# A change to a kernel

A Trainium2 kernel in raw Bass. Each change is traced through the code before it is run; then its result is given, and at the end why.

## The inputs

From the reference program:

~~~python
D_MODEL = 1024
BATCH = 1
SEQ = 1024
DEPTH = 1
PLE_DIM = 256
BRANCH_WIDTH = D_MODEL // 2
HEAD_DIM = 128
RET_HEADS = BRANCH_WIDTH // HEAD_DIM
GDN_HEADS = BRANCH_WIDTH // HEAD_DIM
LRU_WIDTH = BRANCH_WIDTH
LRU_BLOCKS = 8
LRU_C = 8.0
CONV_WIDTH = 4
CHUNK = 64
N_BRANCHES = 3
ROPE_BASE = 10000.0
N_EXPERTS = 64
TOP_K = 8
N_GROUPS = 8
TOPK_GROUPS = 4
EXPERT_FF = 256
SHARED_FF = 256
ROUTED_SCALE = 2.5
MOE_BLOCK = 256
LN_EPS = 1e-5
DN_ALPHA = (2 * DEPTH) ** 0.25
DN_BETA = (8 * DEPTH) ** -0.25
IN_SPLITS = (BRANCH_WIDTH, BRANCH_WIDTH, BRANCH_WIDTH, BRANCH_WIDTH,
             3 * BRANCH_WIDTH, BRANCH_WIDTH, GDN_HEADS, GDN_HEADS,
             LRU_WIDTH, LRU_WIDTH,
             N_BRANCHES * D_MODEL)
D_IN = sum(IN_SPLITS)
kernel_name = 'hybrid_ret_gdn_rglru_moe_deepnorm'
~~~

The reference program's inputs, by name, type and shape:

~~~text
x: float32 [1, 1024, 1024]
p: float32 [1, 1, 1024, 256]
ln_in_g: float32 [1024]
ln_in_b: float32 [1024]
w_in: float32 [1, 1024, 8200]
b_in: float32 [1, 8200]
ret_norm_g: float32 [1, 512]
ret_norm_b: float32 [1, 512]
gdn_conv_w: float32 [1, 4, 1536]
gdn_a_log: float32 [1, 4]
gdn_dt_bias: float32 [1, 4]
gdn_norm_g: float32 [1, 128]
lru_conv_w: float32 [1, 4, 512]
lru_conv_b: float32 [1, 512]
lru_w_r: float32 [1, 8, 64, 64]
lru_b_r: float32 [1, 512]
lru_w_i: float32 [1, 8, 64, 64]
lru_b_i: float32 [1, 512]
lru_lambda: float32 [1, 512]
w_branch: float32 [1, 3, 512, 1024]
w_out: float32 [1, 1024, 1024]
ln1_g: float32 [1, 1024]
ln1_b: float32 [1, 1024]
router_w: float32 [1, 1024, 64]
router_b: float32 [1, 64]
exp_w_gu: float32 [1, 64, 1024, 512]
exp_w_down: float32 [1, 64, 256, 1024]
sh_w_gu: float32 [1, 1024, 512]
sh_w_down: float32 [1, 256, 1024]
ple_w_e: float32 [1, 256, 1024]
ple_w_g: float32 [1, 1024, 1024]
ple_b_g: float32 [1, 1024]
ln2_g: float32 [1, 1024]
ln2_b: float32 [1, 1024]
~~~

## The kernel

This version passes the check below. Parts that the changes do not touch are left out, as marked.

~~~python
import math
from contextlib import ExitStack
import numpy as np
import concourse.bass as bass
from concourse import mybir
F32 = mybir.dt.float32
I32 = mybir.dt.int32
ALU = mybir.AluOpType
ACT = mybir.ActivationFunctionType
AX = mybir.AxisListType
P = 128
SEQ = 1024
D = 1024
NT = SEQ // P
KD = D // P
# ... lines 16 to 20 left out
NE = 64
FF = 256
OVB = NE
NBLK = 2 * NE + OVB
RING = 5
PADR = 2 * P
QD = D // 4
QC = QD // 32
# ... lines 29 to 55 left out
CONSTS = {}
def rank_rows(r):
    for last, rows in ((2, 216), (4, 192), (8, 176), (12, 168), (16, 160), (20, 152), (25, 144), (34, 136)):
# ... lines 59 to 68 left out
PLACES = place_order()
# ... lines 70 to 128 left out
def build(nc, a, out):
    ctx = ExitStack()
    with ctx:
# ... lines 132 to 136 left out
        PS = ctx.enter_context(nc.psum_tensor("banks", [P, 8, 512], F32))
        h_d = nc.dram_tensor("h_scratch", (P, NT, D), F32).ap()
        gb_d = nc.dram_tensor("row_scratch", (2 * NT * H, P), F32).ap()
        hx_d = nc.dram_tensor("hx_scratch", (SEQ + PADR, D), F32).ap()
        hp_d = nc.dram_tensor("hp_scratch", (SEQ + PADR, D), F32).ap()
        gt_d = nc.dram_tensor("gt_scratch", (SEQ + PADR, NE), F32).ap()
# ... lines 143 to 160 left out
        ident = const("ident")
        nhalf = carve(64)
        upper = const("upper")
# ... lines 164 to 196 left out
            def take(n):
                at[0] += n
                assert at[0] <= end, (at[0], end)
                return A[:, at[0] - n:at[0]]
# ... lines 201 to 222 left out
        take = lay(top[0], top[0] + CH * SEQ)
# ... lines 224 to 295 left out
        def ret_sync(sp):
# ... lines 297 to 307 left out
            for i in range(2):
                pads = slice(SEQ + i * P, SEQ + (i + 1) * P)
                sp.dma_start(hx_d[pads, :], zero).then_inc(pads_in, 16)
                sp.dma_start(hp_d[pads, :], zero).then_inc(pads_in, 16)
                sp.dma_start(acc_d[pads, :], zero).then_inc(pads_in, 16)
                sp.dma_start(gt_d[pads, :], zero[:, 0:NE]).then_inc(pads_in, 16)
# ... lines 314 to 329 left out
        def ret_tensor(pe):
# ... lines 331 to 345 left out
            nc.tensor.transpose(PS[:, 0, 0:2 * KD], gb16, ident[0:2 * KD, 0:2 * KD]).then_inc(a_gbt, 1)
# ... lines 347 to 465 left out
        def ret_scalar(act):
            act.dma_start(ident, a["consts"][:, 0:P]).then_inc(a_id, 16)
# ... lines 468 to 470 left out
            nc.scalar.activation(gb_col, PS[:, 0, 0:2 * KD], ACT.Copy).then_inc(a_gbt, 1)
# ... lines 472 to 509 left out
            def turned(t):
# ... lines 511 to 514 left out
                nc.scalar.activation(qTs, PS[:, 2, :], ACT.Copy).then_inc(r_qT, 1)
                act.wait_ge(r_tk, t + 1)
                nc.scalar.activation(kTs, PS[:, 3, :], ACT.Copy).then_inc(r_kT, 1)
# ... lines 518 to 856 left out
        S = [X[:, i, :] for i in range(2)]
# ... lines 858 to 952 left out
        def gdn_tensor(pe):
# ... lines 954 to 1026 left out
            nc.tensor.transpose(PS[0:2 * NT * H, 2, P:2 * P], row_cols, ident).then_inc(p_rt, 1)
# ... lines 1028 to 1044 left out
            def key_products(t):
                ts = slice(t * P, (t + 1) * P)
# ... lines 1047 to 1102 left out
            def turn(i):
# ... lines 1104 to 1107 left out
                for hh in range(H):
                    last = nc.tensor.transpose(hd(PS[:, i % 2, :], hh), hd(X[:, t, :], hh), ident)
# ... lines 1110 to 1125 left out
            def out_rows(t):
# ... lines 1127 to 1129 left out
                for hh in range(H):
                    last = nc.tensor.transpose(hd(PS[:, 7, :], hh), hd(on[t % 2], hh), ident)
# ... lines 1132 to 1134 left out
            for t in range(NT):
                ts = slice(t * P, (t + 1) * P)
# ... lines 1137 to 1157 left out
                for hh in range(H):
                    last = nc.tensor.matmul(hd(PS[:, bank, :], hh), raw[:, 8 + hh, ts], hd(vnew[t % 2], hh), start=True, stop=(t == 0))
                    if t:
                        last = nc.tensor.matmul(hd(PS[:, bank, :], hh), raw[:, hh, ts], hd(S[t % 2], hh), start=False, stop=True)
# ... lines 1162 to 1169 left out
        def gdn_scalar(act):
# ... lines 1171 to 1175 left out
            def first_copied(u):
# ... lines 1177 to 1180 left out
                nc.scalar.activation(raw[:, 2 * u, 3 + HALF:3 + SEQ], PS[:, q_bank(Q_AT + 7 * u), :], ACT.Copy).then_inc(r_cb, 1)
            def first_tap(n):
# ... lines 1183 to 1191 left out
                nc.scalar.activation(raw[:, c, 0:3], col("b_qkv", c).broadcast_to([P, 3]), ACT.Copy, scale=-1.0)
# ... lines 1193 to 1207 left out
            def lru_rates(c):
# ... lines 1209 to 1212 left out
                for i in range(4):
                    g, half = i // 2, i % 2
                    act.wait_ge(l_gate, 4 * c + i + 1)
                    nc.scalar.activation((rg, ig)[g][:, half * HALF:(half + 1) * HALF], PS[:, 4 + i, :],
                                         ACT.Sigmoid, bias=col(("lru_br", "lru_bi")[g], c)).then_inc(l_gev, 1)
# ... lines 1218 to 1245 left out
            nc.scalar.activation(by_tile(beta), gba[:, :, 0:H], ACT.Sigmoid).then_inc(g_act, 1)
# ... lines 1247 to 1257 left out
            nc.scalar.activation(row_sb, PS[0:2 * NT * H, 2, P:2 * P], ACT.Copy).then_inc(p_rs, 1)
# ... lines 1259 to 1273 left out
            def turned(i):
                act.wait_ge(i_T, i - BY_BLOCK + 1)
                nc.scalar.activation(Xt[:, i % NT, :], PS[:, i % 2, :], ACT.Copy).then_inc(i_Td, 1)
            for i in range(NT, LEVELS * NT + 2):
                if i < LEVELS * NT:
# ... lines 1279 to 1283 left out
                    if i < (LEVELS - 1) * NT:
                        nc.scalar.activation(Pm[i % 2][:, 0:HB], PS[:, 2 + i % 2, 0:HB], ACT.Copy).then_inc(i_Pc, 1)
                    else:
                        nc.scalar.activation(Pm[i % 2][HP:P, 0:H * HP], PS[HP:P, 2 + i % 2, 0:H * HP], ACT.Copy).then_inc(i_Pc, 1)
                if BY_BLOCK <= i - 2 < (LEVELS - 1) * NT:
                    turned(i - 2)
            def w_rows(t):
# ... lines 1291 to 1293 left out
                nc.scalar.activation(nwT[t % 2], PS[:, 2, :], ACT.Copy).then_inc(c_wTc, 1)
            act.wait_ge(p_qd, NT)
            w_rows(0)
            for t in range(NT):
# ... lines 1298 to 1300 left out
                nc.scalar.activation(vnew[t % 2], PS[:, 3, :], ACT.Copy).then_inc(c_vnc, 1)
# ... lines 1302 to 1307 left out
        def gdn_vector(v):
# ... lines 1309 to 1318 left out
            link(nc.vector.tensor_scalar(negm, upper, -1.0, 1e30, ALU.add, ALU.mult))
# ... lines 1320 to 1347 left out
            def q_added(u, o):
                if o == 1:
                    q_add(u, 1, 1, q_out(u, 0, 0), q_out(u, 0, 1))
                elif o == 2:
                    q_add(u, 2, 1, q_u, q_out(u, 0, 1))
                elif o == 3:
                    q_add(u, 3, 3, q_out(u, 0, 1), q_u)
                elif o == 4:
                    q_add(u, 4, 3, q_out(u, 1, 0), q_u)
                    q_add(u, 4, 4, q_out(u, 1, 1), q_out(u, 0, 1))
                elif o == 5:
# ... lines 1359 to 1513 left out
            for i in range(NT, LEVELS * NT):
# ... lines 1515 to 1520 left out
                elif s == LEVELS - 2:
# ... lines 1522 to 1565 left out
        def gdn_gpsimd(pool):
# ... lines 1567 to 1603 left out
            for t in range(NT):
                ts = slice(t * H, (t + 1) * H)
# ... lines 1606 to 1608 left out
                nc.gpsimd.tensor_tensor(rs[:, 0:H], ss[:, 0:H], rq2[:, ts], ALU.mult).then_inc(c_rs, 1)
# ... lines 1610 to 1614 left out
                nc.gpsimd.tensor_tensor(rs[:, 0:H], rs[:, 0:H], rq[:, ts], ALU.mult).then_inc(c_rs, 1)
# ... lines 1616 to 1625 left out
        take = lay(CONSTS["level"][0], CONSTS["ranks"][0])
# ... lines 1627 to 1632 left out
        take = lay(M_W0 + M_SLOT, G_Y)
# ... lines 1634 to 1686 left out
        def mix_tensor(pe):
            S1, S2, S3, S4 = WS
            T1, T2, T3, T4 = TS
            for i in range(UNITS):
# ... lines 1691 to 1715 left out
                elif i % PAIRS == 0:
# ... lines 1717 to 1730 left out
        def mix_scalar(act):
# ... lines 1732 to 1735 left out
            for i in range(UNITS):
# ... lines 1737 to 1744 left out
                nc.scalar.activation(sg[0, 1], PS[:, 7 * i % 4, :], ACT.Copy).then_inc(m_act, 1)
                for q, (c, half) in enumerate(BLOCKS):
                    act.wait_ge(m_dve, 7 * i + (2, 4, 6, 7)[q])
                    nc.scalar.activation(sg[c, half], sg[c, half], ACT.Sigmoid,
                                         bias=col("b_mg", ORDER[i // PAIRS] * KD + i % PAIRS * 2 + c)).then_inc(m_act, 1)
                act.wait_ge(m_b, 7 * i + 1)
                nc.scalar.activation(br[0, 1], PS[:, 4 + 7 * i % 4, :], ACT.Copy).then_inc(m_bc, 1)
# ... lines 1752 to 1870 left out
        with nc.Block() as block:
            @block.sync
# ... lines 1873 to 1876 left out
            @block.tensor
# ... lines 1878 to 1881 left out
            @block.scalar
# ... lines 1883 to 1886 left out
            @block.vector
# ... lines 1888 to 1891 left out
            @block.gpsimd
            def _(pool):
                ret_gpsimd(pool)
                gdn_gpsimd(pool)
                mix_gpsimd(pool)
            AC, R2 = after_mT, after_mT + NT * D
            R3, R3_END = O_W, ARENA - 540
            take = lay(R3_END, ARENA)
# ... lines 1900 to 1906 stand in the diff
            g_row, b_row = take(D), take(D)
            st = take(NT * 12).rearrange("p (t j s) -> p t j s", t=NT, j=2)
            mv = take(NT * 2).rearrange("p (t s) -> p t s", t=NT)
            rstd = take(NT)
            wr = take(KD * NE).rearrange("p (k e) -> p k e", k=KD)
# ... lines 1912 to 1914 left out
            E_GU = R2 + 3264
# ... lines 1916 to 1955 left out
            GU, DN = KD * 2 * FF, 2 * D
            NS = NE - 1
# ... lines 1958 to 1964 left out
            xg_spill, gt_spill, yo_spill = rows_at(D), rows_at(NE), rows_at(D)
            quad_i = rows_at(4 * P).bitcast(I32)
            X_SIZE = KD * 224
            assert 8 * rank_rows(0) <= 2 * D and rank_rows(0) <= 224
            xT = [carve(X_SIZE, R3 + 2048 + i * X_SIZE) for i in range(2)]
# ... lines 1970 to 1974 left out
            gate_spill = take(2)[:, 0:1]
            i_row, o_row = (take(2).bitcast(I32)[:, 0:1] for _ in range(2))
# ... lines 1977 to 2005 left out
            f_gu, f_sl, f_up, f_hid, f_dn, f_acc, f_tp, f_pT, f_em, f_sg, f_pr, f_chain, f_sl2, f_slq, f_stp, f_int = (
# ... lines 2007 to 2012 left out
            (x_gate, x_xt, x_xa, x_xv, x_g, x_u, x_sl, x_hid, x_dn, x_ya, x_yv, x_out) = (sem("x_" + n) for n in (
                "gate", "xt", "xa", "xv", "g", "u", "sl", "hid", "dn", "ya", "yv", "out"))
            (s_w, s_idx, s_in, s_gate, s_xt, s_xe, s_gu, s_sl, s_hid, s_dn, s_y, s_out) = (sem("s_" + n) for n in (
                "w", "idx", "in", "gate", "xt", "xe", "gu", "sl", "hid", "dn", "y", "out"))
            x_ht, x_hc = sem("x_hid_turned"), sem("x_hid_columns")
            x_clean = sem("x_clean")
            KEPT = 2 * PU + 2
            t_hT = carve(KD * 2 * P, CONSTS["level"][0]).rearrange("p (k s) -> p k s", k=KD)
            t_pT = carve(2 * 2 * P, CONSTS["level"][0] + KD * 2 * P).rearrange("p (f s) -> p f s", f=2)
            assert CONSTS["level"][0] + (KD + 2) * 2 * P <= CONSTS["ranks"][0]
            t_wg = carve(KD * HALF, E_GU).rearrange("p (k n) -> p k n", k=KD)
            t_we = carve(2 * HALF, E_GU + GU).rearrange("p (f n) -> p f n", f=2)
            t_bg = carve(HALF, E_GU + GU + 2 * HALF)[0:1, :]
            t_y = [carve(HALF, base + i * HALF) for i in range(2)]
# ... lines 2027 to 2045 left out
            def more(r):
                return place_rows(r) - P
            def groups(r):
                return -(-more(r) // 32)
            def width(r):
                return P + 32 * groups(r)
            def landed(r, second):
                return sum(16 * ((groups(q) if second else 4) + 1) for q in range(r % 2, r + 1, 2) if more(q) or not second)
            def chunks(r):
                return sum(2 if more(q) else 1 for q in range(r))
            def pair(r):
                return 2 * (r % 3)
            def singles(r):
                return sum(not more(q) for q in range(r))
            def table(eng, ap, i, most):
                return eng.value_load(ap[0:1, bass.ds(i, 1)], min_val=0, max_val=most)
            def n_spills(eng):
                return eng.value_load(spills[0:1, 0:1], min_val=1, max_val=OVB)
            def by_k(ap, n):
                return ap[:, 0:KD * n].rearrange("p (k n) -> p k n", k=KD)
            def by_f(ap, n):
                return ap[:, 0:2 * n].rearrange("p (f n) -> p f n", f=2)
            def bank4(b, n):
                return PS[:, b, 0:4 * n].rearrange("p (k n) -> p k n", k=4)
            def bank2(b, n):
                return PS[:, b, 0:2 * n].rearrange("p (f n) -> p f n", f=2)
            @block.sync
            def _(sp):
# ... lines 2074 to 2102 left out
                sp.dma_start(hx_d[0:SEQ, :].rearrange("(t p) d -> p t d", p=P), h).then_inc(o_st, 16)
                sp.wait_ge(e_g, 1)
                sp.dma_start(gt_d[0:SEQ, :].rearrange("(t p) e -> p t e", p=P),
# ... lines 2106 to 2108 left out
                def gate_up_in(r):
                    e = table(sp, rank_e, r, NE - 1)
                    if r == 0:
                        sp.wait_ge(f_dn, 2 * NT)
                    elif r == 1:
                        sp.wait_ge(f_p7, 7 * PPAIRS)
                    elif r < RING:
                        sp.wait_ge(f_p7, 7 * PU)
                        if r >= 3:
                            sp.wait_ge(f_sg, KEPT)
                    else:
                        sp.wait_ge(x_u, r - RING + 1)
                    sp.dma_start(two_rows(gu[r % RING]), gu_v[bass.ds(e, 1)].rearrange("a p c two n -> p (a c) (two n)")).then_inc(x_wg[r % RING], 16)
                def down_in(r):
                    e = table(sp, rank_e, r, NE - 1)
                    if 0 < r < RING:
                        sp.wait_ge(f_st[r - 1], 32)
                    elif r:
                        sp.wait_ge(x_dn, chunks(r - RING + 1))
                    sp.dma_start(dn[r % RING], dn_v[bass.ds(e, 1)].rearrange("a p f n -> p (a f) n")).then_inc(x_wd[r % RING], 16)
# ... lines 2129 to 2138 left out
                sp.dma_start(spill_f[0:OVB, :], slot_v[P:NBLK, :]).then_inc(f_sl2, 16)
# ... lines 2140 to 2146 left out
                for r in range(3, NS):
# ... lines 2148 to 2150 left out
                sp.wait_ge(x_u, NS - RING + 1)
                sp.dma_start(n_g, row("ln2_g", 0, D)).then_inc(n_par, 16)
                sp.dma_start(n_b, row("ln2_b", 0, D)).then_inc(n_par, 16)
                sp.wait_ge(x_u, NS - RING + 2)
                sp.wait_ge(x_dn, chunks(NS - RING + 2))
                n = n_spills(sp)
                with sp.Fori(0, n) as j:
                    e = table(sp, spill_e, j, NE - 1)
                    sp.wait_ge(s_dn, j + 1)
                    sp.dma_start(two_rows(gu[RING - 1]), gu_v[bass.ds(e, 1)].rearrange("a p c two n -> p (a c) (two n)")).then_inc(s_w, 16)
                    sp.dma_start(dn[RING - 1], dn_v[bass.ds(e, 1)].rearrange("a p f n -> p (a f) n")).then_inc(s_w, 16)
                sp.wait_ge(x_u, NS - 2)
                sp.wait_ge(x_dn, chunks(NS - 2))
                sp.dma_start(t_we, a["ple_w_e"].rearrange("(f p) n -> p f n", p=P)[:, :, HALF:D]).then_inc(f_wg, 16)
                sp.dma_start(t_bg, a["ple_b_g"][HALF:D].rearrange("(a n) -> a n", a=1)).then_inc(f_wg, 16)
                sp.dma_start(t_wg, wg_v[:, :, HALF:D]).then_inc(f_wg, 16)
# ... lines 2167 to 2175 left out
            @block.tensor
            def _(pe):
                def turn_tile(t):
                    pe.wait_ge(o_n, t + 1)
                    for j in range(2):
# ... lines 2181 to 2183 left out
                        for c in range(4):
                            k = 4 * j + c
                            last = nc.tensor.transpose(PS[:, i % 2, c * P:(c + 1) * P], h[:, t, k * P:(k + 1) * P], ident)
# ... lines 2187 to 2274 left out
                nc.tensor.matmul(PS[:, 2, 0:NE], e_col[0:NE, 1:2].broadcast_to([NE, P]), ident[0:NE, 0:NE], start=True, stop=True)
                nc.tensor.matmul(PS[:, 2, NE:2 * NE], e_col[0:NE, 2:3].broadcast_to([NE, P]), ident[0:NE, 0:NE],
# ... lines 2277 to 2281 left out
                nc.tensor.matmul(PS[0:1, 3, 2 * P:3 * P], e_col[:, 3:4], ident, start=True, stop=True).then_inc(e_rows, 1)
                pe.wait_ge(f_p, 16)
                pe.wait_ge(f_up, 3)
                for t in range(0, NT, 2):
                    if t >= 4:
                        pe.wait_ge(f_pT, t // 2 - 1)
                    for c in range(4):
                        tt, f = t + c // 2, c % 2
                        last = nc.tensor.transpose(PS[:, 4 + (t // 2) % 2, c * P:(c + 1) * P], pt[:, tt, f * P:(f + 1) * P], ident)
# ... lines 2291 to 2302 left out
                def gate_product(g, idx, x, w):
# ... lines 2304 to 2306 left out
                    elif n >= 2:
# ... lines 2308 to 2319 left out
                def slots_turned():
                    pe.wait_ge(f_sl2, 32)
                    pe.wait_ge(f_slq, 1)
                    nc.tensor.transpose(PS[:, 0, 0:P], slot_f, ident)
                    nc.tensor.transpose(PS[:, 0, P:NBLK], spill_f[0:OVB, :], ident[0:OVB, 0:OVB])
                    for g in range(4):
                        last = nc.tensor.matmul(PS[:, 1, g * P:(g + 1) * P],
                                                slot_q[:, g * P:(g + 1) * P], ident, start=True, stop=True)
# ... lines 2328 to 2380 left out
                def hidden(r):
# ... lines 2382 to 2385 left out
                    pe.wait_ge(x_xt, chunks(r + 1))
                    if r >= 3:
                        pe.wait_ge(x_hid, r - 2)
                        pe.wait_ge(x_ya, chunks(r - 2))
                        pe.wait_ge(x_yv, chunks(r - 2))
                    x = by_k(xT[r % 2], width(r))
                    if more(r):
# ... lines 2393 to 2396 left out
                        last = nc.tensor.matmul(PS[:, pair(r), :], x[:, k, :], gu[r % RING][:, k, :],
                                                start=(k == 0), stop=(k == KD - 1))
                    last.then_inc(x_u, 1)
                def hidden_columns(r):
                    pe.wait_ge(x_hid, r + 1)
# ... lines 2402 to 2407 stand in the diff
                for r in range(NS):
# ... lines 2409 to 2418 stand in the diff
                        pe.wait_ge(x_hc, singles(r) + 1)
                    pe.wait_ge(x_wd[r % RING], 16 * (r // RING) + 16)
                    if r:
                        pe.wait_ge(x_ya, chunks(r - 1) + 1)
                        pe.wait_ge(x_yv, chunks(r - 1) + 1)
# ... lines 2424 to 2429 stand in the diff
                        down_two(dn[r % RING], by_f(hidT[r % 2], n), more(r), pair(r)).then_inc(x_dn, 1)
                    elif more(r):
# ... lines 2432 to 2445 stand in the diff
                    pe.wait_ge(x_ya, chunks(NS - 1))
# ... lines 2447 to 2452 stand in the diff
                    pe.wait_ge(s_y, 2 * j + 2)
# ... lines 2454 to 2467 stand in the diff
                def first_copied(i):
                    if i == 0:
                        act.wait_ge(m_acc, 4 * UNITS)
                    else:
                        act.wait_ge(o_res, 11 * (i - 1) + 7)
                    act.wait_ge(o_job, 7 * i + 1)
                    nc.scalar.activation(o_sum, PS[:, 4 + 7 * i % 4, :], ACT.Copy).then_inc(o_u, 1)
                first_copied(0)
                first_copied(1)
                for i in range(2 * NT):
# ... lines 2478 to 2481 left out
                    nc.scalar.activation(hT[:, 4 * j:4 * j + 4, t * P:(t + 1) * P],
                                         PS[:, i % 2, :].rearrange("p (c s) -> p c s", c=4), ACT.Copy).then_inc(o_hT, 1)
                    if j:
# ... lines 2485 to 2487 left out
                        for e in range(2):
                            perm = nc.scalar.activation(hp[t % 2].rearrange("p (q c e j) -> p q c e j", q=4, c=QC // 2, e=2)[:, :, :, e, :],
                                                        h[:, t, :].rearrange("p (c q j e) -> p q c j e", q=4, c=QC // 2, e=2)[:, :, :, :, e],
                                                        ACT.Copy)
                        perm.then_inc(o_perm, 1)
                act.wait_ge(e_lg, NT)
                nc.scalar.activation(sc, PS[:, 2, :], ACT.Sigmoid).then_inc(e_sc, 1)
                for q in range(4):
# ... lines 2496 to 2501 left out
                    nc.scalar.activation(up[q % 2], PS[:, 5 + 2 * (q % 2), :], ACT.Copy).then_inc(f_up, 1)
                for i in range(NT // 2):
                    act.wait_ge(f_tp, i + 1)
                    nc.scalar.activation(pT[:, :, 2 * i * P:(2 * i + 2) * P].rearrange("p f (t s) -> p t f s", t=2),
                                         PS[:, 4 + i % 2, :].rearrange("p (t f s) -> p t f s", t=2, f=2),
                                         ACT.Copy).then_inc(f_pT, 1)
                for g in range(PU):
                    for half in range(2):
                        act.wait_ge(f_ad, 9 * g + 8 + half)
                        nc.scalar.activation(pg[g % 2][half], pg[g % 2][half], ACT.Sigmoid).then_inc(f_sg, 1)
                act.wait_ge(f_p7, 7 * PU)
                act.wait_ge(f_em, 2 * PU)
                nc.scalar.activation(t_hT, hT[:, :, LATE * P:SEQ], ACT.Copy).then_inc(f_sg, 1)
                nc.scalar.activation(t_pT, pT[:, :, LATE * P:SEQ], ACT.Copy).then_inc(f_sg, 1)
                def y_half(r, out, gate, n, c, bank):
                    act.wait_ge(x_gate, c + 1)
                    if r >= 2:
                        act.wait_ge(x_out, 16 * chunks(r - 1))
                    act.wait_ge(x_dn, c + 1)
                    last = nc.scalar.activation(out[r % 2][0:n, 0:HALF], PS[0:n, bank, :], ACT.Copy, scale=gate[r % 2][0:n, :])
                    if n <= 32:
                        last = nc.scalar.activation(out[r % 2][0:n, HALF:2 * HALF], PS[64:64 + n, bank, :], ACT.Copy,
                                                    scale=gate[r % 2][0:n, :])
                    last.then_inc(x_ya, 1)
                def outputs(r):
# ... lines 2527 to 2532 stand in the diff
                        act.wait_ge(x_g, r + 1 - singles(r))
                    else:
                        act.wait_ge(x_u, r + 1)
                    if r >= 2:
# ... lines 2537 to 2562 stand in the diff
                    if t == LATE - 2:
                        late_gate(1)
                    if t < LATE:
                        act.wait_ge(n_in[t], 16)
                    else:
# ... lines 2568 to 2570 left out
                    nc.scalar.activation(n_junk[0], acc[:, t, :], ACT.Copy, scale=-1.0 / D, accum_out=n_neg[:, t:t + 1]).then_inc(n_mean, 1)
# ... lines 2572 to 2574 left out
            @block.vector
            def _(v):
                link = chained(v, o_chain)
                o_u2 = br_v
                def out_weight_sum(x):
# ... lines 2580 to 2582 left out
                    elif x == 2:
# ... lines 2584 to 2586 left out
                    elif x == 3:
# ... lines 2588 to 2591 left out
                def out_token_sum(i, x):
# ... lines 2593 to 2595 left out
                    elif x == 2:
                        v.wait_ge(o_t, 4 * i + 1)
                        nc.vector.tensor_tensor(dst, mixed(i, 1, 1), mixed_sum(i, 1), ALU.subtract).then_inc(o_t, 1)
                    elif x == 3:
# ... lines 2600 to 2603 left out
                def out_ops(i, at):
# ... lines 2605 to 2619 left out
                    elif idx == 2:
                        ready(1)
                        nc.vector.tensor_tensor(hs(0, 0), hs(0, 0), ps, ALU.add).then_inc(o_res, 1)
                    elif idx == 1:
# ... lines 2624 to 2626 left out
                    elif idx == 3:
# ... lines 2628 to 2671 left out
                        out_token_sum(i + 1, 4)
                    out_ops(i, 5)
                    norm_stats(2 * i, 11 * i + 10)
                    out_ops(i, 6)
                    norm_stats(2 * i + 1, 11 * i + 11)
# ... lines 2677 to 2682 stand in the diff
                v.wait_ge(e_par, 64)
                v.wait_ge(e_sc, 1)
                s3 = sel.rearrange("p (t e) -> p t e", t=NT)
                link(nc.vector.tensor_tensor(s3, sc.rearrange("p (t e) -> p t e", t=NT),
                                             rb.unsqueeze(1).broadcast_to([P, NT, NE]), ALU.add))
# ... lines 2688 to 2731 left out
                link(nc.vector.tensor_tensor(eq_e[0:NE, :], eq_e[0:NE, :], upper[0:NE, 0:NE], ALU.mult))
# ... lines 2733 to 2739 left out
                nc.vector.tensor_copy(spill_e[0:1, 0:1], PS[0:1, 3, P + NE - 1:P + NE]).then_inc(e_tab, 1)
# ... lines 2741 to 2751 left out
                link(nc.vector.tensor_scalar(spills[0:1, 0:1], cnt[0:1, NE - 1:NE], 1.0, float(OVB), ALU.add, ALU.min))
                link(nc.vector.tensor_tensor(spill, cnt, nblk, ALU.subtract))
                link(nc.vector.tensor_scalar(spill, spill, float(P), float((2 * NS + 1) * P), ALU.mult, ALU.add))
# ... lines 2755 to 2768 left out
                nc.vector.tensor_copy(spill_e[0:1, 1:OVB], PS[0:1, 3, 2 * P:2 * P + OVB - 1]).then_inc(e_tab, 1)
                def gate_weight_sum(u, x):
# ... lines 2771 to 2775 left out
                    elif x == 2:
                        v.wait_ge(f_ws, 4 * u + 1)
                        nc.vector.tensor_tensor(PW[2], PW[1], gate_quarter(u, 0, 0), ALU.subtract).then_inc(f_ws, 1)
                    elif x == 3:
# ... lines 2780 to 2786 left out
                def gate_token_sum(g, x):
# ... lines 2788 to 2793 left out
                    elif x == 2:
                        v.wait_ge(f_ts, 4 * g + 1)
                        nc.vector.tensor_tensor(dst, gate_tokens(i, 1, 1), PT[0], ALU.subtract).then_inc(f_ts, 1)
                    elif x == 3:
# ... lines 2798 to 2828 left out
                def gated(g, half):
                    u, t = g // PPAIRS, 2 * (g % PPAIRS) + half
                    v.wait_ge(f_em, 2 * g + half + 1)
                    v.wait_ge(f_sg, 2 * g + half + 1)
# ... lines 2833 to 2840 left out
                def turn(rows, r, lo, n):
                    x = by_k(xT[r % 2], width(r))[:, :, lo:lo + 32 * n].rearrange("p c (g i) -> p g c i", i=32)
                    src = rows[r % 2][:, 0:n * QD].rearrange("p (g c j) -> p g c j", g=n, j=32)
                    nc.vector.transpose(x, src).then_inc(x_xt, 1)
                def rows_in(r):
# ... lines 2846 to 2849 left out
                    if more(r):
                        v.wait_ge(x_inB[r % 2], landed(r, True))
                        turn(xgB, r, P, groups(r))
                for g in range(PU):
# ... lines 2854 to 2878 left out
                    if g == SLOTS_AT:
                        v.wait_ge(f_stp, 1)
                        nc.vector.tensor_scalar(quad_i, PS[:, 1, :], 4.0, const("quad"), ALU.mult, ALU.add)
                        nc.vector.tensor_copy(slot_i, PS[:, 0, 0:NBLK]).then_inc(f_int, 1)
# ... lines 2883 to 2885 left out
                v.sem_inc(s_y, 2)
                def y_half(r, out, gate, n, c, bank):
                    g = gate[r % 2][0:n, :]
                    if r >= 2:
                        v.wait_ge(x_out, 16 * chunks(r - 1))
                    v.wait_ge(x_gate, c + 1)
                    if n <= 32:
                        v.wait_ge(x_ya, c + 1)
# ... lines 2894 to 2897 left out
                        last.then_inc(x_yv, 1)
# ... lines 2899 to 2901 left out
                    nc.vector.tensor_scalar(out[r % 2][0:n, HALF:2 * HALF], src, g, None, ALU.mult).then_inc(x_yv, 1)
                def gates_in(r):
                    e = table(v, rank_e, r, NE - 1)
                    if r >= 2:
                        v.wait_ge(x_ya, chunks(r - 1))
                        v.wait_ge(x_yv, chunks(r - 1))
                    v.wait_ge(x_inA[r % 2], landed(r, False))
                    nc.vector.tensor_scalar(gateA[r % 2], gtA[r % 2][:, bass.ds(e, 1)], 1.0, None, ALU.mult).then_inc(x_gate, 1)
                    if more(r):
                        v.wait_ge(x_inB[r % 2], landed(r, True))
                        nc.vector.tensor_scalar(gateB[r % 2][0:more(r), :], gtB[r % 2][0:more(r), bass.ds(e, 1)], 1.0, None,
                                                ALU.mult).then_inc(x_gate, 1)
                def outputs(r):
# ... lines 2915 to 2920 stand in the diff
                v.wait_ge(f_sg, KEPT)
                for r in range(NS):
                    n = place_rows(r)
                    if r + 1 < NS:
                        rows_in(r + 1)
                    v.wait_ge(x_sl, r + 1)
                    v.wait_ge(x_u, r + 1)
                    if more(r):
                        if r >= 2:
                            v.wait_ge(x_dn, chunks(r - 1))
                        nc.vector.tensor_tensor(by_f(hidT[r % 2], n), by_f(sl[r % 2], n), bank2(pair(r) + 1, n),
                                                ALU.mult).then_inc(x_hid, 1)
# ... lines 2933 to 2938 stand in the diff
                        gates_in(r + 1)
# ... lines 2940 to 2957 stand in the diff
                    v.wait_ge(f_sg, KEPT + i + 1)
                    nc.vector.tensor_tensor(t_y[i], t_y[i], PS[:, 4 + i, :], ALU.mult).then_inc(f_pr, 1)
                    v.wait_ge(n_in[LATE + i], 16)
                    v.wait_ge(f_pr, 2 * PU + 2 * i + 1)
                    dst = acc[:, LATE + i, HALF:D]
                    nc.vector.tensor_tensor(dst, dst, t_y[i], ALU.add).then_inc(f_pr, 1)
# ... lines 2964 to 2978 left out
            @block.gpsimd
            def _(pool):
# ... lines 2981 to 2990 left out
                for t in range(NT):
                    for k in range(TOPK):
# ... lines 2993 to 2995 left out
                        nc.gpsimd.indirect_dma_start(
                            out=slot_d, out_offset=bass.IndirectOffsetOnAxis(ap=pos_i[:, i:i + 1], axis=0),
                            in_=tok_id[:, t:t + 1], in_offset=None).then_inc(e_slots[i % 2], 16)
                def gather(rows, table, at, n, done, last=SEQ - 1):
                    nc.gpsimd.indirect_dma_start(
                        out=rows[0:n, :], out_offset=None, in_=table,
                        in_offset=bass.IndirectOffsetOnAxis(ap=at, axis=0),
                        bounds_check=last, oob_is_err=False).then_inc(done, 16)
                def gather_place(r):
                    block, i = 2 * PLACES[r], r % 2
                    for g in range(4):
                        gather(xgA[i][:, g * QD:(g + 1) * QD], hq_d, quad_i[:, g * P + block:g * P + block + 1], P, x_inA[i], 4 * SEQ - 1)
                    gather(gtA[i], gt_d, slot_i[:, block:block + 1], P, x_inA[i])
                    if more(r):
                        for g in range(groups(r)):
                            gather(xgB[i][:, g * QD:(g + 1) * QD], hq_d, quad_i[:, g * P + block + 1:g * P + block + 2], P, x_inB[i], 4 * SEQ - 1)
                        gather(gtB[i], gt_d, slot_i[0:more(r), block + 1:block + 2], more(r), x_inB[i])
                def add_rows(rows, block, n):
                    nc.gpsimd.indirect_dma_start(
                        out=acc_d, out_offset=bass.IndirectOffsetOnAxis(ap=slot_i[0:n, block:block + 1], axis=0),
                        in_=rows[0:n, :], in_offset=None, bounds_check=SEQ - 1, oob_is_err=False,
                        compute_op=ALU.add).then_inc(x_out, 16)
                def add_place(r):
                    c, block = chunks(r), 2 * PLACES[r]
# ... lines 3020 to 3024 left out
                    pool.wait_ge(x_ya, c + 1)
                    pool.wait_ge(x_yv, c + 1)
                    add_rows(yoA[r % 2], block, P)
                    if more(r):
                        pool.wait_ge(x_ya, c + 2)
                        pool.wait_ge(x_yv, c + 2)
                        add_rows(yoB[r % 2], block + 1, more(r))
# ... lines 3032 to 3042 left out
                gather_place(0)
                gather_place(1)
                for r in range(2, NS + 2):
                    if r < NS:
# ... lines 3047 to 3072 stand in the diff
                    nc.gpsimd.indirect_dma_start(out=gt_spill, out_offset=None, in_=gt_d,
                                                 in_offset=bass.IndirectOffsetOnAxis(ap=i_row, axis=0)).then_inc(s_in, 16)
# ... lines 3075 to 3081 stand in the diff
                    if t < ON_DVE:
                        pool.wait_ge(n_stat, t + 2)
                        nc.gpsimd.tensor_scalar(pair_rs, n_mv[:, t:t + 2, 1], LN_EPS, None, ALU.add).then_inc(n_rstd, 1)
                    else:
                        pool.wait_ge(n_sq, t + 2 - ON_DVE)
# ... lines 3087 to 3115 left out
    before = np.broadcast_to(np.arange(NG)[None, :] < np.arange(NG)[:, None], (NT, NG, NG))
# ... lines 3117 to 3133 left out
~~~

## The check

Each version is built for the chip and then run in the instruction-level simulator with its race detector on. The run must end, and the outputs must be finite and agree with the reference within bounds. A version can fail by a data race, a semaphore race, a deadlock, NaN or inf, wrong values, a read of memory that it has not written, or a refusal by the build. The simulator fills memory that was never written with NaN and refuses most reads of bytes that still belong to an earlier tile. The race detector takes semaphore waits and drains, with what follows from them, as order. Queue order serves between TensorE's matmuls and transposes, except in the row-tile case below; on another engine it does not order a compute instruction's write after an earlier compute instruction's read, whatever the distance. It also counts as data races, when nothing orders them, two engines on one PSUM bank and 32-partition quadrant, reads included; two matmuls from different row tiles of one tiling mode into one bank and quadrant; and two Pool instructions in which different Q7 cores both read or both write the same 16 partitions, the cores being counted from each operand's start partition. A wait on an engine's compute instruction covers its earlier compute instructions. Most reads of SBUF or PSUM bytes last written under another tensor's name are refused, padding included.

## Change 1, to the kernel above

~~~diff
--- before.py
+++ after.py
@@ -1900,7 +1900,8 @@
             pos_i = take(NT * TOPK).bitcast(I32)
             slot_i = take(NBLK).bitcast(I32)
             rank_e = take(NE).bitcast(I32)
-            spill_e = take(OVB).bitcast(I32)
+            spill_raw = take(OVB + 2)
+            spill_e = spill_raw.bitcast(I32)
             spills = take(2).bitcast(I32)
             h = tok3(carve(NT * D, AC))
             take = lay(R2, R3)
@@ -2402,6 +2403,10 @@
                     for f in range(2):
                         last = nc.tensor.transpose(PS[:, pair(r) + 1, f * P:(f + 1) * P], sl[r % 2][:, f * P:(f + 1) * P], ident)
                     last.then_inc(x_ht, 1)
+                def spill_turned():
+                    for k in range(KD):
+                        last = nc.tensor.transpose(PS[:, k // 4, (k % 4) * P:(k % 4 + 1) * P], xg_spill.rearrange("p (c i e) -> p c e i", c=QC // 2, e=2)[:, k // 2, k % 2, :], ident)
+                    last.then_inc(s_xt, 1)
                 pe.sem_inc(s_dn, 1)
                 pe.wait_ge(f_int, 1)
                 hidden(0)
@@ -2409,10 +2414,16 @@
                     n = place_rows(r)
                     if r == 1:
                         pe.wait_ge(f_pr, 2 * PU)
-                    if not more(r):
+                    if not more(r) and r + 1 < NS:
                         hidden_columns(r)
                     if r + 1 < NS:
                         hidden(r + 1)
+                    if r + 2 == NS:
+                        pe.wait_ge(s_in, 32)
+                        pe.wait_ge(x_hid, NS - 2)
+                        pe.wait_ge(x_ya, chunks(NS - 2))
+                        pe.wait_ge(x_yv, chunks(NS - 2))
+                        spill_turned()
                     if more(r):
                         pe.wait_ge(x_hid, r + 1)
                     else:
@@ -2424,6 +2435,8 @@
                     else:
                         pe.wait_ge(f_pr, 2 * PU)
                     down(dn[r % RING], by_f(hidT[r % 2], n), 0, P, 6).then_inc(x_dn, 1)
+                    if r + 2 == NS:
+                        hidden_columns(NS - 1)
                     if more(r) > 64:
                         down(dn[r % RING], by_f(hidT[r % 2], n), P, more(r), pair(r)).then_inc(x_dn, 1)
                     elif more(r) > 32:
@@ -2432,14 +2445,6 @@
                         down_four(dn[r % RING], by_f(hidT[r % 2], n), more(r), pair(r)).then_inc(x_dn, 1)
                 n = n_spills(pe)
                 with pe.Fori(0, n) as j:
-                    pe.wait_ge(s_in, 32 * j + 32)
-                    pe.wait_ge(x_hid, NS - 2)
-                    pe.wait_ge(x_hc, singles(NS))
-                    pe.wait_ge(x_ya, chunks(NS - 2))
-                    pe.wait_ge(x_yv, chunks(NS - 2))
-                    for k in range(KD):
-                        last = nc.tensor.transpose(PS[:, k // 4, (k % 4) * P:(k % 4 + 1) * P], xg_spill.rearrange("p (c i e) -> p c e i", c=QC // 2, e=2)[:, k // 2, k % 2, :], ident)
-                    last.then_inc(s_xt, 1)
                     pe.wait_ge(s_w, 32 * j + 32)
                     pe.wait_ge(s_xe, 2 * j + 2)
                     pe.wait_ge(x_hid, NS - 1)
@@ -2447,6 +2452,8 @@
                     pe.wait_ge(x_yv, chunks(NS - 1))
                     gate_up(gu[RING - 1], by_k(xT[1], P), P, 2, 0)
                     gate_up(gu[RING - 1], by_k(xT[1], P), P, 2, 1).then_inc(s_gu, 1)
+                    pe.wait_ge(s_in, 32 * j + 64)
+                    spill_turned()
                     pe.wait_ge(s_hid, j + 1)
                     pe.wait_ge(x_ya, chunks(NS))
                     pe.wait_ge(x_yv, chunks(NS))
@@ -2454,14 +2461,16 @@
                     down(dn[RING - 1], by_f(hidT[1], P), 0, P, 6).then_inc(s_dn, 1)
                 pe.wait_ge(f_wg, 32 + 48)
                 pe.wait_ge(f_sg, KEPT)
+                pe.wait_ge(x_ya, chunks(NS - 1))
+                pe.wait_ge(x_yv, chunks(NS - 1))
                 for i in range(2):
                     ts = slice(i * P, (i + 1) * P)
                     for f in range(2):
                         last = nc.tensor.matmul(PS[:, 4 + i, :], t_pT[:, f, ts], t_we[:, f, :], start=(f == 0), stop=(f == 1))
                     last.then_inc(f_em, 1)
-                    nc.tensor.matmul(PS[:, i, :], upper[0:1, :], t_bg, start=True, stop=False)
+                    nc.tensor.matmul(PS[:, 2 + i, :], upper[0:1, :], t_bg, start=True, stop=False)
                     for k in range(KD):
-                        last = nc.tensor.matmul(PS[:, i, :], t_hT[:, k, ts], t_wg[:, k, :], start=False, stop=(k == KD - 1))
+                        last = nc.tensor.matmul(PS[:, 2 + i, :], t_hT[:, k, ts], t_wg[:, k, :], start=False, stop=(k == KD - 1))
                     last.then_inc(f_p7, 1)
             @block.scalar
             def _(act):
@@ -2527,6 +2536,8 @@
                     y_half(r, yoA, gateA, P, chunks(r), 6)
                     if more(r):
                         y_half(r, yoB, gateB, more(r), chunks(r) + 1, pair(r))
+                def spill_rows():
+                    nc.scalar.activation(by_k(xT[1], P)[:, 0:4, :], bank4(0, P), ACT.Copy).then_inc(s_xe, 1)
                 for r in range(NS):
                     n = place_rows(r)
                     if more(r):
@@ -2537,26 +2548,31 @@
                         act.wait_ge(x_hid, r - 1)
                         act.wait_ge(x_ht, singles(r - 1))
                     nc.scalar.activation(sl[r % 2][:, 0:2 * n], PS[:, pair(r), 0:2 * n], ACT.Silu).then_inc(x_sl, 1)
-                    if r:
+                    if r and r + 1 < NS:
                         outputs(r - 1)
+                    if r + 1 == NS:
+                        act.wait_ge(s_xt, 1)
+                        spill_rows()
                     if not more(r):
                         act.wait_ge(x_ht, singles(r) + 1)
                         if r >= 2:
                             act.wait_ge(x_dn, chunks(r - 1))
                         nc.scalar.activation(hidT[r % 2][:, 0:2 * P], PS[:, pair(r) + 1, 0:2 * P], ACT.Copy).then_inc(x_hc, 1)
+                    if r + 1 == NS:
+                        outputs(r - 1)
                 outputs(NS - 1)
                 n = n_spills(act)
                 with act.Fori(0, n) as j:
-                    act.wait_ge(s_xt, j + 1)
-                    nc.scalar.activation(by_k(xT[1], P)[:, 0:4, :], bank4(0, P), ACT.Copy).then_inc(s_xe, 1)
                     act.wait_ge(s_gu, j + 1)
                     nc.scalar.activation(by_f(sl[1], P), bank2(2, P), ACT.Silu).then_inc(s_sl, 1)
+                    act.wait_ge(s_xt, j + 2)
+                    spill_rows()
                     act.wait_ge(s_gate, j + 1)
                     act.wait_ge(s_dn, j + 2)
                     nc.scalar.activation(yo_spill[:, 0:HALF], PS[:, 6, :], ACT.Copy, scale=gate_spill).then_inc(s_y, 1)
                 def late_gate(i):
                     act.wait_ge(f_p7, 7 * PU + i + 1)
-                    nc.scalar.activation(t_y[i], PS[:, i, :], ACT.Sigmoid).then_inc(f_sg, 1)
+                    nc.scalar.activation(t_y[i], PS[:, 2 + i, :], ACT.Sigmoid).then_inc(f_sg, 1)
                 late_gate(0)
                 for t in range(ON_DVE, NT):
                     i = t - ON_DVE
@@ -2677,6 +2693,7 @@
                 norm_apply(NT - 2)
                 norm_apply(NT - 1)
                 link = chained(v, e_chain)
+                nc.vector.memset(spill_raw[0:1, OVB:OVB + 2], 0.0)
                 nc.vector.memset(one_e, 1.0)
                 nc.vector.memset(ones, 1.0)
                 link(nc.vector.tensor_tensor(strict, upper, ident, ALU.subtract))
@@ -2915,6 +2932,10 @@
                     y_half(r, yoA, gateA, P, chunks(r), 6)
                     if more(r):
                         y_half(r, yoB, gateB, more(r), chunks(r) + 1, pair(r))
+                def spill_gate(e):
+                    nc.vector.tensor_scalar(gate_spill, gt_spill[:, bass.ds(e, 1)], 1.0, None, ALU.mult).then_inc(s_gate, 1)
+                def spill_rows():
+                    nc.vector.tensor_copy(by_k(xT[1], P)[:, 4:8, :], bank4(1, P)).then_inc(s_xe, 1)
                 v.wait_ge(e_tab, 2)
                 gates_in(0)
                 v.wait_ge(f_em, 2 * PU)
@@ -2933,6 +2954,11 @@
                     else:
                         nc.vector.tensor_tensor(sl[r % 2][:, 0:FF], sl[r % 2][:, 0:FF], PS[:, pair(r), FF:2 * FF],
                                                 ALU.mult).then_inc(x_hid, 1)
+                    if r + 1 == NS:
+                        v.wait_ge(s_in, 32)
+                        spill_gate(table(v, spill_e, 0, NE - 1))
+                        v.wait_ge(s_xt, 1)
+                        spill_rows()
                     if r:
                         outputs(r - 1)
                     if r + 1 < NS:
@@ -2940,18 +2966,18 @@
                 outputs(NS - 1)
                 n = n_spills(v)
                 with v.Fori(0, n) as j:
-                    e = table(v, spill_e, j, NE - 1)
-                    v.wait_ge(s_in, 32 * j + 32)
-                    v.wait_ge(s_y, 2 * j + 2)
-                    nc.vector.tensor_scalar(gate_spill, gt_spill[:, bass.ds(e, 1)], 1.0, None, ALU.mult).then_inc(s_gate, 1)
-                    v.wait_ge(s_xt, j + 1)
-                    nc.vector.tensor_copy(by_k(xT[1], P)[:, 4:8, :], bank4(1, P)).then_inc(s_xe, 1)
                     v.wait_ge(s_sl, j + 1)
                     v.wait_ge(s_gu, j + 1)
                     nc.vector.tensor_tensor(by_f(hidT[1], P), by_f(sl[1], P), bank2(3, P), ALU.mult).then_inc(s_hid, 1)
+                    v.wait_ge(s_xt, j + 2)
+                    spill_rows()
                     v.wait_ge(s_gate, j + 1)
                     v.wait_ge(s_dn, j + 2)
                     nc.vector.tensor_scalar(yo_spill[:, HALF:2 * HALF], PS[:, 7, :], gate_spill, None, ALU.mult).then_inc(s_y, 1)
+                    e = table(v, spill_e, j + 1, NE - 1)
+                    v.wait_ge(s_in, 32 * j + 64)
+                    v.wait_ge(s_y, 2 * j + 4)
+                    spill_gate(e)
                 link = chained(v, n_chain)
                 def late_sum(i):
                     v.wait_ge(f_em, 2 * PU + i + 1)
@@ -3047,26 +3073,30 @@
                         pool.wait_ge(x_xt, chunks(r - 1))
                         pool.wait_ge(x_gate, chunks(r - 1))
                         gather_place(r)
-                    elif r == NS:
-                        gather(xg_spill, hx_d, slot_i[:, 2 * NS:2 * NS + 1], P, s_in)
-                        gather(gt_spill, gt_d, slot_i[:, 2 * NS:2 * NS + 1], P, s_in)
+                    else:
+                        block = NS + r
+                        if r > NS:
+                            pool.wait_ge(s_xt, 1)
+                            pool.wait_ge(s_gate, 1)
+                        gather(xg_spill, hx_d, slot_i[:, block:block + 1], P, s_in)
+                        gather(gt_spill, gt_d, slot_i[:, block:block + 1], P, s_in)
                     if r >= 3:
                         add_place(r - 3)
                 add_place(NS - 1)
                 pool.wait_ge(x_out, 16 * chunks(NS))
                 n = n_spills(pool)
                 with pool.Fori(0, n) as j:
-                    pool.wait_ge(s_in, 32 * j + 32)
+                    pool.wait_ge(s_in, 32 * j + 64)
                     pool.nop(nofuse=True)
                     nc.gpsimd.tensor_copy(o_row, slot_i[:, bass.ds(j + 2 * NS, 1)]).then_inc(s_idx, 1)
-                    nc.gpsimd.tensor_copy(i_row, slot_i[:, bass.ds(j + 2 * NS + 1, 1)]).then_inc(s_idx, 1)
+                    nc.gpsimd.tensor_copy(i_row, slot_i[:, bass.ds(j + 2 * NS + 2, 1)]).then_inc(s_idx, 1)
                     pool.wait_ge(s_idx, 2 * j + 2)
                     pool.wait_ge(s_y, 2 * j + 4)
                     pool.nop(nofuse=True)
                     nc.gpsimd.indirect_dma_start(out=acc_d, out_offset=bass.IndirectOffsetOnAxis(ap=o_row, axis=0),
                                                  in_=yo_spill, in_offset=None, compute_op=ALU.add).then_inc(s_out, 16)
-                    pool.wait_ge(s_xt, j + 1)
-                    pool.wait_ge(s_gate, j + 1)
+                    pool.wait_ge(s_xt, j + 2)
+                    pool.wait_ge(s_gate, j + 2)
                     pool.nop(nofuse=True)
                     nc.gpsimd.indirect_dma_start(out=xg_spill, out_offset=None, in_=hx_d,
                                                  in_offset=bass.IndirectOffsetOnAxis(ap=i_row, axis=0)).then_inc(s_in, 16)
@@ -3075,7 +3105,7 @@
                     pool.wait_ge(s_out, 16 * j + 16)
                     pool.nop(nofuse=True)
                 pool.sem_inc(n_go, 1)
-                pool.wait_ge(s_in, 32 * n + 32)
+                pool.wait_ge(s_in, 32 * n + 64)
                 pool.nop(nofuse=True)
                 for t in range(0, NT, 2):
                     pair_rs = n_rs[:, t:t + 2]
~~~

### Trace

1. Hunks in order.
- `spill_raw = take(OVB + 2)`, `spill_e` its bitcast; `spills` moves two words.
- PE gets `spill_turned()` (xg_spill to banks 0, 1, `s_xt`). At r = NS-2 it runs once after `hidden(NS-1)`, and `hidden_columns(NS-1)` moves behind `down(NS-2)`.
- PE spill loop: head transposes removed, next block's transposes after `gate_up`.
- Late products: banks 0, 1 become 2, 3, with two waits added.
- ACT and DVE: first `spill_rows()` (xT[1], `s_xe`) at r = NS-1, ACT `outputs(NS-2)` later; loop copies for the next block.
- DVE: memset of the `spill_raw` tail; `spill_gate` one block ahead.
- Pool: blocks 126 and 127 gathered, loop index +2, `s_in` and `s_xt` counts +1 block.

2. Space. The region from `ARENA - 540` takes 64 + 192 + 64 + 66 + 2 = 388 words, under 540. The takes on lines 1900 to 1904 are all of them before the next `lay`. Whether another carve uses the remainder is not printed.

3. Indices. NS = 63, NBLK = 192, n ≤ 64. `j + 2 * NS + 2` reaches 63 + 128 = 191, the last column, which `slot_v[P:NBLK]` and `tensor_copy(slot_i, PS[:, 0, 0:NBLK])` fill. `block = NS + r` gives 126 and 127. Could a builder bound j at 64 and refuse 192? The passing `table(sp, spill_e, j, ...)` on 64 entries would then have been refused too, so that closes.

4. `spill_e[j + 1]` reaches 64, in the memset tail. The memset precedes linked DVE instructions, and a wait on a later one covers it. For n < 64 the value read is `spill_e[n]`, whose entry for an unused block comes from omitted lines (2741 to 2751). It is written by the copy of `spill_e[0:1, 1:OVB]`; whether it stays at most 63 cannot be seen. Its gate is never used.

5. Banks at r = 61. pair(60) = 0, pair(61) = 2, pair(62) = 4. `spill_turned` overwrites 0, 1. `x_hid >= 61` covers DVE's read for place 60 and, through `x_sl`, ACT's Silu. `x_ya`, `x_yv >= chunks(61)` cover outputs(60). The `x_hc` copy of bank 1 was awaited before down(60). Closed.

6. Can PE block there? `s_in >= 32` comes from Pool at r = 63, after add_place(59), which needs outputs(59). ACT runs outputs(60) in its trip 61 after Silu(61), with x_u = 62 and down(60) already issued; DVE likewise. gather_place(62) needs x_xt and x_gate of chunks(61), both from place 60. PE gets through.

7. Next: PE needs x_hid of place 61, or x_hc if that place is single, each given in trip 61. down(61) runs, then `hidden_columns(62)` waits x_hid = 63. DVE multiplies place 62 after x_sl = 63; ACT reaches Silu(62) with x_u = 63. ACT then waits s_xt = 1 (set), copies, waits x_ht, writes hidT[0] with x_dn ≥ chunks(61), increments x_hc, and only then outputs(61), which PE's down(62) awaits. DVE's outputs(61) follows its spill copy. No cycle. This relies on place 62 being single; the place order is in omitted lines.

8. Pool r = 64 waits s_xt and s_gate ≥ 1, then gathers, then add_place(61). Does outputs(62) need that? It waits x_out for chunks(61), thus add_place(60), issued at r = 63. Closed.

9. xT[1]. 62 is even, so place 62 uses xT[0]. xT[1] was last read by hidden(61), and ACT and DVE have x_u = 63 first. In loop j both wait s_gu ≥ j+1 before rewriting it. Banks 0, 1 are rewritten only after `s_xe >= 2j+2`.

10. Counts. Before the loop s_in = 64, s_xt = 1, s_xe = 2, s_gate = 1, s_y = 2, s_dn = 1. j = 0: gate_up, s_in ≥ 64 met, s_xt = 2, copies s_xe = 4, s_hid = 1, down s_dn = 2, s_y = 4, s_gate = 2, Pool gathers to 96. A middle trip j = 5 wants s_in = 224 = 64 + 5·32, met. The last wants 32n+32, met by n-1 loop gathers; after it s_in = 32n+64, the final wait. The two gathers share `s_in`, yet each wait asks for the full sum, and no further gather starts before s_xt and s_gate prove PE and DVE passed it. The Trainium skill's DMA page warns about exactly this sharing ("DMA: Bandwidth & Descriptors"); the handshake answers it.

11. `s_xe` has two incrementing engines. Could ACT's second copy stand in for DVE's first? It needs s_xt ≥ 2, which PE sets after s_xe ≥ 2. No. `s_y`: the next increments need the next down, after PE's own wait of 2j+2.

12. yo_spill. ACT rewrites it in j+1 while scatter j may still read it? s_gate for j+1 now rests on s_in ≥ 32j+64, gathers issued before scatter j, so that former link is lost. However, s_dn ≥ j+3 follows PE's `wait_ge(s_in, 32 * j + 64)` of trip j+1, i.e. 32j+96, gathers issued behind scatter j. DVE has the same link. The relation is the old one: a later Pool DMA's completion standing behind an earlier DMA's read; the DMA page states that reading guarantee only within one queue of one engine.

13. Small rows. i_row is rewritten after s_in ≥ 32j+96, the completion of its gathers; o_row after `s_out`. gate_spill is rewritten after s_y ≥ 2j+4, behind both readers. xg_spill is refilled after s_xt ≥ j+2, gt_spill after s_gate ≥ j+2. hidT[1] is rewritten after s_gu ≥ j+1, which follows the previous down: "MATMULs start and complete in program order" (PSUM page).

14. First gather. Rows skipped by `bounds_check` keep old bytes; block 126 did so before. Block 127 now also skips instead of reading pad rows, leaving block 126's rows. Those feed only pad rows of `acc_d`, since o_row sends them at or above SEQ if the empty slots hold pad numbers (their fill is omitted).

15. Loop banks 2, 3 keep x_hid ≥ 62 and x_ya, x_yv ≥ chunks(62); x_hc of every single was awaited before its down. Banks 6, 7 keep chunks(63). The concurrent accesses sit on separate banks: PE in 0, 1 while ACT is in 2 and DVE in 3.

16. Late part. Banks 2, 3: PE has s_hid ≥ n, behind s_sl. Banks 4, 5: place 62 is read out before down(62). Leftover banks 0, 1 are untouched, so the unread-to-the-end `spill_rows` copies do not collide. DVE's final copy to xT[1] is not ordered before ACT's `t_y` write. Would they overlap? `base` is not printed. Norm loads wait n_go, which Pool gives after s_gate ≥ n+1 and s_y ≥ 2n+2, so both final copies precede them.

17. Weighing. No printed line yields a certain fault. The riskiest new access is the transposes into banks 0, 1 during place 61, closed by `pe.wait_ge(x_hid, NS - 2)` with the two output waits. Remaining doubt lies in `spill_e[n]`'s range, `base` and the place order. The forecast is a pass.

Verdict before the run: it passes the check (chance of passing: 71 in 100).

### Result

The version passed the check. It also gave the right result on a Trainium2 chip.

## Why change 1 passed

A near version failed with a data race:

~~~text
PsumBankConflict: PSUM bank conflict (core 0): PE WRITE(banks) and the earlier Activation READ(banks) both use PSUM bank 0, partitions 0-31, and nothing orders them: the earlier instruction is Activation instruction #719 and engine PE is only synchronized with Activation instructions through #718.
Prior Instruction I-14174 : ACT Activation wait:S[s_xt]>=R[Activation_tmp_14171] out=[dt.float32@arena_set+48648:[[53000, 128], [1, 512]]] in=[dt.float32@banks_set:[[4096, 128], [1, 512]], 0, 1, 0] func=ActivationFunctionType.Copy  update:S[s_xe]++1
[cut]
~~~

From that version to this one:

~~~diff
--- before.py
+++ after.py
@@ -2462,4 +2462,6 @@
                 pe.wait_ge(f_wg, 32 + 48)
                 pe.wait_ge(f_sg, KEPT)
+                pe.wait_ge(x_ya, chunks(NS - 1))
+                pe.wait_ge(x_yv, chunks(NS - 1))
                 for i in range(2):
                     ts = slice(i * P, (i + 1) * P)
@@ -2467,7 +2469,7 @@
                         last = nc.tensor.matmul(PS[:, 4 + i, :], t_pT[:, f, ts], t_we[:, f, :], start=(f == 0), stop=(f == 1))
                     last.then_inc(f_em, 1)
-                    nc.tensor.matmul(PS[:, i, :], upper[0:1, :], t_bg, start=True, stop=False)
+                    nc.tensor.matmul(PS[:, 2 + i, :], upper[0:1, :], t_bg, start=True, stop=False)
                     for k in range(KD):
-                        last = nc.tensor.matmul(PS[:, i, :], t_hT[:, k, ts], t_wg[:, k, :], start=False, stop=(k == KD - 1))
+                        last = nc.tensor.matmul(PS[:, 2 + i, :], t_hT[:, k, ts], t_wg[:, k, :], start=False, stop=(k == KD - 1))
                     last.then_inc(f_p7, 1)
             @block.scalar
@@ -2571,5 +2573,5 @@
                 def late_gate(i):
                     act.wait_ge(f_p7, 7 * PU + i + 1)
-                    nc.scalar.activation(t_y[i], PS[:, i, :], ACT.Sigmoid).then_inc(f_sg, 1)
+                    nc.scalar.activation(t_y[i], PS[:, 2 + i, :], ACT.Sigmoid).then_inc(f_sg, 1)
                 late_gate(0)
                 for t in range(ON_DVE, NT):
~~~

The new last trip is the weak place. In each spill trip PE now runs `spill_turned()` into banks 0 and 1, and ACT and DVE copy them out with `spill_rows()`. The next trip's `pe.wait_ge(s_xe, 2 * j + 2)` tells PE that both copies are done, but after trip n-1 there is no next trip. PE's last word from ACT in that trip is `pe.wait_ge(s_hid, j + 1)`, which through `s_sl` covers only the Silu; its `s_y` wait covers an earlier trip.

The near version still wrote the late products to `PS[:, i, :]`. Its message names a PE write and ACT's Copy that waits on `s_xt` and increments `s_xe`, both on bank 0, with PE synchronised only through #718, likely that Silu. The PE write is likely the first late bias product.

The passing version writes `PS[:, 2 + i, :]`, and `late_gate` reads the same banks. The last readers of banks 2 and 3 in the loop are the Silu and the DVE product, both covered by `s_hid`. The added `x_ya` and `x_yv` waits repeat bounds that PE already meets inside the loop, so the bank move carries the fix.

The rule that two engines may not meet unordered on one PSUM bank and quadrant, reads included, stands in the PSUM page and the message.

The trace in hindsight. Step 16 decided it: "Leftover banks 0, 1 are untouched", with banks 2 and 3 behind `s_hid`. Step 17 named another access as the riskiest, the transposes during place 61; the near run points to the late products. Steps 5, 7 and 16 rested on place 62 (and 60) being single, step 4 on the omitted fill of `spill_e`, step 14 on the fill of empty slots, and step 3 on a guess about the builder. The build and simulator pass settles these for the tested input. `base` stays unseen, and step 16 ordered the final copies before the norm loads, not before the `t_y` write; no race was reported there. For the scatter's read in step 12, the simulator settles nothing about the chip; one correct chip run shows no harm, not an order.

To carry over. When a loop is rotated so that each trip prepares the next, check the last trip's leftover reads: the wait that covered them stands in a trip that never comes, so code after the loop needs another PSUM bank or quadrant, or some wait or barrier that covers those reads.
